# A change to a kernel

A Trainium2 kernel in raw Bass. Each change is traced through the code before it is run; then its result is given, and at the end why.

## The inputs

From the reference program:

~~~python
D_MODEL = 1024
BATCH = 1
SEQ = 256
DEPTH = 1
HEAD_DIM = 64
BLK = 128
A_GROUPS = ((128, 1), (512, 4), (2048, 16))
A_HEADS = 4
B_Q_HEADS = 8
B_KV_HEADS = 2
B_WINDOW = 128
C_HEADS = 4
N_BRANCH = 3
NUM_BUCKETS = 32
MAX_DISTANCE = max(w for w, _ in A_GROUPS)
D_FF = 4 * D_MODEL
CONV_WIDTH = 3
EPS = 1e-6
A_WIDTH = A_HEADS * HEAD_DIM
B_WIDTH = B_Q_HEADS * HEAD_DIM
C_WIDTH = C_HEADS * HEAD_DIM
B_GROUP = B_Q_HEADS // B_KV_HEADS
N_A_GROUP_HEADS = len(A_GROUPS) * A_HEADS
N_BIAS_HEADS = N_A_GROUP_HEADS + B_Q_HEADS
A_QKV_COLS = 3 * N_A_GROUP_HEADS * HEAD_DIM
B_Q_COLS = B_WIDTH
B_KV_COLS = 2 * B_KV_HEADS * HEAD_DIM
C_QKV_COLS = 3 * C_WIDTH
GATE_COLS = N_BRANCH * D_MODEL
OFF_B_Q = A_QKV_COLS
OFF_B_KV = OFF_B_Q + B_Q_COLS
OFF_C = OFF_B_KV + B_KV_COLS
OFF_GATE = OFF_C + C_QKV_COLS
IN_COLS = OFF_GATE + GATE_COLS
SCALE = HEAD_DIM ** -0.5
DEPTH_2 = 2
NA_HEADS = 8
GQA_Q_HEADS = 8
GQA_KV_HEADS = 2
GRID_W = 64
NA_WIN_ROWS = 8
NA_WIN_COLS = 16
def setup_inputs(seed=0):
    out = dict(first_inputs(seed))
    for name, value in second_inputs(seed + 1).items():
        if name != "x":
            out[name + "_2"] = value
    return out
def setup_inputs(seed=0):
    import zlib
    import numpy as np
    out = dict(_drawn_inputs(seed))
    spreads = {}
    factors = {'sinks': 4.972,
     'conv_b': 3.249,
     'norm_mix_2': 8.0,
     'gate_bias_2': 8.0,
     'qk_norm_2': 8.0,
     'na_rpb_2': 6.713,
     'swa_sink_2': 8.0,
     'norm_ffn_2': 8.0}
    for name, (base, spread) in spreads.items():
        noise = np.random.default_rng([zlib.crc32(name.encode()), seed]).standard_normal(out[name].shape)
        drawn = base * np.exp(spread * noise) if base else spread * noise
        out[name] = __import__('jax').numpy.asarray(drawn.astype(out[name].dtype))
    for name, factor in factors.items():
        out[name] = (out[name] * factor).astype(out[name].dtype)
    return out
~~~

## The kernel

This version passes the check below. Parts that the changes do not touch are left out, as marked.

~~~python
# ... lines 1 to 4 stand in the diff
F32 = mybir.dt.float32
F32R = mybir.dt.float32r
BF16 = mybir.dt.bfloat16
U32 = mybir.dt.uint32
ACT = mybir.ActivationFunctionType
ALU = mybir.AluOpType
AX = mybir.AxisListType
P = 128
D = 1024
S = 256
TT = S // P
KC = D // P
HD = 64
SCALE = HD ** -0.5
EPS = 1e-6
NEG = -1e30
LOWEST = -3.0e38
GC = 256
GW = KC * GC
HW = GW // 2
HC = KC // 2
SLOTS = 3
IN_QKV, IN_GATE, BR, WO = 15, 12, 4, 4
FF_BLOCKS = 32
TOK_1 = (6, 7, 8, 14)
G_GATE = IN_QKV
G_BR = IN_QKV + IN_GATE
G_WO = G_BR + BR
G_FF = G_WO + WO
G_LAYER = G_FF + FF_BLOCKS + FF_BLOCKS // 2
L_PROJ, L_GATE, L_PQ = 9, 8, 8
LG_GATE = L_PROJ
LG_BR = LG_GATE + L_GATE
LG_WO = LG_BR + BR
LG_PQ = LG_WO + WO
L_GROUPS = LG_PQ + L_PQ
LAYERS = 2
GROUPS = G_LAYER + LAYERS * L_GROUPS
HALVES, L_HALVES = 2 * GROUPS, 2 * L_GROUPS
F_HALF, L_HALF = 2 * G_FF, 2 * G_LAYER
F_BODY = 6
assert L_HALVES % SLOTS == 0 and F_BODY % SLOTS == 0
A_H, A_G, B_H, C_H = 4, 3, 8, 4
VAR = 4
EW = 384
NB_BUCKETS = 32
WO_ORDER = [(0, 0), (1, 0), (0, 1), (1, 1)] + [(g, h) for g in range(2, WO) for h in range(2)]
WO_HALVES = [2 * g + h for g, h in WO_ORDER]
NQ = 8
QK_HEADS = 3 * NQ + 2
QKW = QK_HEADS * HD
EARLY = 2
ROWS = 4
GRID_W = 64
# ... lines 59 to 63 left out
TOPK = 16
# ... lines 65 to 67 left out
RING = SETS * SET
# ... lines 69 to 72 left out
C_ID, C_TURN, C_BM, C_NB, C_NA, C_SW, C_COS, C_SIN, C_IOTA, C_END = np.cumsum(
# ... lines 74 to 99 left out
        before = self.base + self.n
# ... lines 101 to 107 left out
def build(nc, x_in, wstream, consts, onehot, relb, par1, par2, rpb, experts, out):
    ctx = ExitStack()
    with ctx:
        def sb(name, shape, dt=F32):
            return ctx.enter_context(nc.sbuf_tensor(name, shape, dt))
        def sem(name):
            return ctx.enter_context(nc.semaphore(name))
# ... lines 115 to 120 left out
        CONST = sb("consts", [P, C_END])
# ... lines 122 to 128 left out
        ps = ctx.enter_context(nc.psum_tensor("ps", [P, 8 * 512], F32))
        na_rows = nc.dram_tensor("na_rows", [LAYERS, P, NQ, NA_KK * GRID_W], F32).ap()
        scratch = nc.dram_tensor("bias_rows", [20, VAR * EW], F32).ap()
        def carve(region, at, *shape):
            n = int(np.prod(shape))
            v = region[:, at:at + n]
            if len(shape) > 1:
                names = "abcd"[:len(shape)]
                v = v.rearrange(f"p ({' '.join(names)}) -> p {' '.join(names)}",
                                **dict(zip(names, shape)))
            return v, at + n
        ident = CONST[:, C_ID:C_ID + P]
        turn = CONST[:, C_TURN:C_TURN + P]
        before = CONST[:, C_BM:C_BM + S]
# ... lines 143 to 170 left out
        erow, _ = carve(work, 0, VAR * EW)
        ohot, _ = carve(work, 2056, VAR * EW)
        relb_sb, _ = carve(work, 2056 + VAR * EW, 20)
# ... lines 174 to 176 left out
        va, b0 = carve(arena, b0, TT, NQ * HD)
# ... lines 178 to 180 left out
        qksq = [carve(work, at, TT, (h1 - h0) * HD)[0] for at, (h0, h1) in zip((2560, 8208), QK_PARTS)]
# ... lines 182 to 195 left out
        negm, sums, rsum = ([SMALL[:, at + 8 * turn:at + 8 * turn + 8] for turn in range(2)] for at in (224, 240, 256))
# ... lines 197 to 202 left out
        DIAG, _ = carve(arena, c0 + 5 * TOPK, RING, P)
        junk = HN
        def bank(b, n=1):
            return ps[:, b * 512:(b + n) * 512]
# ... lines 207 to 226 left out
        low_scores, llow_scores = sem("low_scores"), sem("layer_low_scores")
        scores_ready, logits_ready, probs_ready = sem("scores_ready"), sem("logits_ready"), sem("probs_ready")
        pT_ready, pT_taken = sem("pT_ready"), sem("pT_taken")
        lscores_ready, llogits_ready, lprobs_ready = sem("layer_scores_ready"), sem("layer_logits_ready"), sem("layer_probs_ready")
        lpT_ready, lpT_taken = sem("layer_pT_ready"), sem("layer_pT_taken")
# ... lines 232 to 265 left out
        def norm_act(act, nm, src, l, ready=None, between=None, rows=False, first=0, one=None):
            for t in range(TT):
                if t and between:
                    between()
                if ready is not None:
                    act.wait_ge(x_ready, ready + t + 1)
                ins = nc.scalar.activation(junk[:, t, first:], src(t)[:, first:], ACT.Square, accum_out=ssq[:, t:t + 1])
# ... lines 273 to 280 left out
        def norm_dve_rstd(dve, nm, l, split=None):
            if split is not None:
# ... lines 283 to 286 left out
            if split is not None:
# ... lines 288 to 293 left out
        def norm_dve_pre(dve, nm, l, gain_fm, gain_tok, first=None, at=0, split=None):
            norm_dve_rstd(dve, nm, l, split)
            if gain_tok is None:
# ... lines 297 to 301 left out
            if first is not None:
                split_lo(dve, first, at)
            for b in range(4):
                dve.wait_ge(nm.hi, 4 * l + b + 1)
                if gain_fm is None:
                    ins = nc.vector.tensor_tensor(two(FL, b), bank(b), two(FH, b), ALU.subtract)
                else:
                    for c in (2 * b, 2 * b + 1):
                        ins = nc.vector.scalar_tensor_tensor(out=FL[:, c, :], in0=ps[:, c * S:(c + 1) * S], scalar=gain_fm[:, c:c + 1],
                                                             in1=FH[:, c, :], op0=ALU.mult, op1=ALU.subtract)
                ins.then_inc(nm.hT, 1)
            if first is not None:
                for n in range(first + 1, first + SLOTS):
                    split_lo(dve, n, at)
        def norm_act_hi(act, nm, l, gain_fm, first=None, at=0):
            if first is not None:
                split_hi(act, first, at)
            for b in range(4):
                act.wait_ge(nm.xp, 4 * l + b + 1)
                if gain_fm is None:
                    ins = nc.scalar.activation(two(FH, b), bank(b), ACT.Copy)
                else:
                    for c in (2 * b, 2 * b + 1):
                        ins = nc.scalar.activation(FH[:, c, :], ps[:, c * S:(c + 1) * S], ACT.Copy, scale=gain_fm[:, c:c + 1])
                ins.then_inc(nm.hi, 1)
            if first is not None:
                for n in range(first + 1, first + SLOTS):
                    split_hi(act, n, at)
        def keep_warm(pe, turns, b=4):
            with pe.Fori(0, turns):
                for _ in range(4):
                    nc.tensor.matmul(bank(b), ZERO[:, 0:P], ZERO[:, :], start=True, stop=True)
        def norm_pe(pe, nm, l):
            pe.wait_ge(nm.hn, l * TT + TT)
            for b in range(4):
                for c in (2 * b, 2 * b + 1):
                    for t in range(TT):
                        ins = nc.tensor.transpose(ps[:, c * S + t * P:c * S + (t + 1) * P],
# ... lines 340 to 352 left out
        def ff_result(t):
            return ps[:, t * D:(t + 1) * D]
        def split_hi(act, n, at=0):
            per = 0 if isinstance(at, int) else at.landed
            base = 0 if isinstance(at, int) else at.halves
            act.wait_ge(w_landed[n % SLOTS], per + 16 * (n // SLOTS + 1))
            if n >= SLOTS:
                act.wait_ge(half_done, base + n - SLOTS + 1)
            nc.scalar.activation(WH[:, n % SLOTS, :], W[:, n % SLOTS, :], ACT.Copy).then_inc(w_hi, 1)
        def split_lo(dve, n, at=0):
            base = 0 if isinstance(at, int) else at.halves
            dve.wait_ge(w_hi, base + n + 1)
            nc.vector.tensor_tensor(WL[:, n % SLOTS, :], W[:, n % SLOTS, :], WH[:, n % SLOTS, :], ALU.subtract).then_inc(w_lo, 1)
        def split_pe(pe, n, at=0):
            base = 0 if isinstance(at, int) else at.halves
            pe.wait_ge(w_lo, base + n + 1)
            return WH[:, n % SLOTS, :], WL[:, n % SLOTS, :]
        class At:
            def __init__(self, i, halves):
                self.halves, self.landed = i * halves, i * (16 * halves // SLOTS)
        def product(out, stat, mov, start, stop):
            nc.tensor.matmul(out, stat[0], mov[0], start=start, stop=False)
            nc.tensor.matmul(out, stat[0], mov[1], start=False, stop=False)
            return nc.tensor.matmul(out, stat[1], mov[0], start=False, stop=stop)
        def cols(pair, at, n):
            return tuple(x[:, at:at + n] for x in pair)
        def feat(c, at, n):
            return FH[:, c, at:at + n], FL[:, c, at:at + n]
        def group_fm(pe, g, b, at=0, parts=(range(KC),), also=None, done=0):
            for h in range(2):
                w = split_pe(pe, 2 * g + h, at)
                for j, chunks in enumerate(parts):
                    if j == 0 and h < done:
                        continue
                    for c in chunks:
                        if also and h == 0:
                            also(c)
                        ins = product(ps[:, (b + j) * 512 + h * S:(b + j) * 512 + (h + 1) * S], cols(w, c * P, P), feat(c, 0, S),
                                      c == chunks[0], c == chunks[-1])
                ins.then_inc(half_done, 1)
        def half_tok(pe, n, b, h, at=0, also=None):
            if h == 0:
                nc.tensor.matmul(bank(b), ZERO[:, 0:P], ZERO[:, :], start=True, stop=False)
            w = split_pe(pe, n, at)
            for t in range(TT):
                for c in range(h * HC, (h + 1) * HC):
                    if also and t == 0:
                        also(c)
                    ins = product(ps[:, b * 512 + t * GC:b * 512 + (t + 1) * GC], feat(c, t * P, P), cols(w, c % HC * GC, GC),
                                  False, c == KC - 1 and t == TT - 1)
            ins.then_inc(half_done, 1)
        def group_tok(pe, g, b, at=0, also=None):
            for h in range(2):
                half_tok(pe, 2 * g + h, b, h, at, also)
        class Attn:
# ... lines 408 to 414 stand in the diff
                self.kind, self.bias, self.sink = kind, bias, sink
                self.n = len(rows)
                self.wide = width + (sink is not None)
                self.blocks = self.n * width // P
                self.copies = -(-self.blocks // 4)
                self.fills = self.copies + 1
                self.values = fill + self.copies
# ... lines 422 to 443 stand in the diff
                n = fill + f
                if n >= 2:
                    pe.wait_ge(A.pTt, l * A.fills + n - 1)
                for j, src in enumerate(sources[4 * f:4 * f + 4]):
                    ins = nc.tensor.transpose(ps[:, (4 + n % 2) * 512 + j * P:(4 + n % 2) * 512 + (j + 1) * P], src, ident)
                ins.then_inc(A.pTr, 1)
        def transposed_dve(dve, A, fill, count, dst, l, fills=None):
            for f in fills or range(-(-count // 4)):
                n, m = fill + f, min(4, count - 4 * f)
                dve.wait_ge(A.pTr, l * A.fills + n + 1)
                nc.vector.tensor_copy(dst[:, 4 * f * P:(4 * f + m) * P], ps[:, (4 + n % 2) * 512:(4 + n % 2) * 512 + m * P]).then_inc(A.pTt, 1)
        def probs_pe(pe, A, b, fills, l=0):
            per = b.width // P
            pe.wait_ge(A.probs, l * A.batches + b.at + 1)
            transposes_pe(pe, A, b.fill, [b.L[:, r, k * P:(k + 1) * P] for r in range(b.n) for k in range(per)], l, fills)
        def values_pe(pe, A, b, l=0):
            per = b.width // P
            pe.wait_ge(A.pTt, l * A.fills + b.fill + b.copies)
            out = bank(4 + b.values % 2)
            for r, (_, vals) in enumerate(b.rows):
                for k, v in enumerate(vals):
                    ins = nc.tensor.matmul(out[:, r * HD:(r + 1) * HD], PT[:, r * per + k, :], v,
                                           start=k == 0, stop=k == per - 1)
            ins.then_inc(A.pTr, 1)
        def logits_dve(dve, ch, A, b, l=0):
            if b.sink is not None:
                ch.step(nc.vector.tensor_copy(b.L[:, :, b.width:], b.sink.unsqueeze(2)))
            dve.wait_ge(A.scores, l * A.batches + b.at + 1)
            src, dst, bias = b.ps, b.L[:, :, 0:b.width], b.bias
            if len(bias.shape) == 3 and bias.shape[1] != b.n:
                src = ps[:, 0:b.n * b.width].rearrange("p (n w) -> p n w", n=bias.shape[1])
                dst = LG[b.turn][:, 0:b.n * b.width].rearrange("p (n w) -> p n w", n=bias.shape[1])
            ch.link(nc.vector.scalar_tensor_tensor(out=dst, in0=src, scalar=SCALE, in1=bias,
                                                   op0=ALU.mult, op1=ALU.add))
            nc.vector.tensor_reduce(negm[b.turn][:, 0:b.n], b.L, AX.X, ALU.max, negate=True).then_inc(A.logits, 1)
        def probs_act(act, A, b, half, l=0):
            if half == 0:
                act.wait_ge(A.logits, l * A.batches + b.at + 1)
            for r in range(half * b.n // 2, (half + 1) * b.n // 2):
                ins = nc.scalar.activation(b.L[:, r, :], b.L[:, r, :], ACT.Exp, bias=negm[b.turn][:, r:r + 1],
                                           accum_out=sums[b.turn][:, r:r + 1])
            if half:
                ins.then_inc(A.probs, 1)
        def probs_dve(dve, ch, A, b, fills, l=0):
            transposed_dve(dve, A, b.fill, b.blocks, PT.rearrange("p k n -> p (k n)"), l, fills)
            if b.kind == "softmax" and fills[0] == 0:
                ch.step(nc.vector.reciprocal(rsum[b.turn][:, 0:b.n], sums[b.turn][:, 0:b.n]))
        def heads_dve(dve, ch, A, b, l=0):
            n = b.values
            dve.wait_ge(A.pTr, l * A.fills + n + 1)
            dst, src = O[:, b.q, b.col:b.col + b.n * HD], bank(4 + n % 2)[:, 0:b.n * HD]
            if b.kind == "softmax":
                ch.sync()
                nc.vector.tensor_tensor(dst.rearrange("p (n d) -> p n d", n=b.n), src.rearrange("p (n d) -> p n d", n=b.n),
                                        view(rsum[b.turn], [1, b.n], [0, HD]), ALU.mult).then_inc(A.pTt, 1)
# ... lines 499 to 501 left out
        def stick_act(act, A, b):
            act.wait_ge(A.scores, b.at + 1)
            n = b.n * b.width
            nc.scalar.activation(beta[b.turn][:, 0:n], ps[:, 0:n], ACT.Sigmoid, scale=SCALE)
            nc.scalar.activation(keeps[:, b.turn, 0:n], ps[:, 0:n], ACT.Sigmoid, scale=-SCALE).then_inc(A.logits, 1)
        def stick_dve(dve, ch, A, b):
# ... lines 508 to 512 left out
            dve.wait_ge(A.logits, b.at + 1)
            k3 = keeps[:, b.turn, 0:n].rearrange("p (n w) -> p n w", n=b.n)
# ... lines 515 to 520 left out
            b3 = beta[b.turn][:, 0:n].rearrange("p (n w) -> p n w", n=b.n)
# ... lines 522 to 524 left out
        def heads_first(batches):
            batches[-2].values += EARLY
            batches[-1].fill += EARLY
            batches[-1].values += EARLY
        def heads_parts(eng, A, fill, l, fills):
            for f in fills:
                n = fill + f
                src = bank(6 + f if f < EARLY else 4 + n % 2)
                if eng is nc.scalar:
                    eng.wait_ge(A.pTr, l * A.fills + n + 1)
# ... lines 535 to 538 left out
        def turn_heads(pe, A, fill, l, fills):
            tiles = [O[:, t, c * P:(c + 1) * P] for c in range(KC) for t in range(TT)]
            if fills[0] >= EARLY:
                transposes_pe(pe, A, fill, tiles, l, fills)
                return
            for f in fills:
                for j, src in enumerate(tiles[4 * f:4 * f + 4]):
                    ins = nc.tensor.transpose(ps[:, (6 + f) * 512 + j * P:(6 + f) * 512 + (j + 1) * P], src, ident)
                ins.then_inc(A.pTr, 1)
        def early_heads_pe(pe, A, b, taken, l=0):
            pe.wait_ge(*taken)
            pe.wait_ge(A.pTt, l * A.fills + b.fill)
            turn_heads(pe, A, b.fill + b.copies, l, range(EARLY))
        def early_branch_pe(pe, A, b, g0, chunks, l=0, at=0):
            pe.wait_ge(A.pTt, l * A.fills + b.fill + b.copies + EARLY)
            for h in range(2):
                first_branch(pe, 2 * g0 + h, 0, h, chunks, at)
        def first_branch(pe, n, b, h, chunks, at):
            w = split_pe(pe, n, at)
            for c in chunks:
                product(ps[:, b * 512 + h * S:b * 512 + (h + 1) * S], cols(w, c * P, P), feat(c, 0, S), c == chunks[0], c == chunks[-1])
        def branches_pe(pe, A, fill, g0, parts, l=0, at=0):
            pe.wait_ge(A.pTt, l * A.fills + fill + EARLY)
            turn_heads(pe, A, fill, l, range(EARLY, 4))
            first_branch(pe, 2 * g0 + 2, 3, 0, parts[0], at)
            pe.wait_ge(A.pTt, l * A.fills + fill + 4)
            for g in range(BR):
                if g >= 2:
                    pe.wait_ge(br_taken, g - 1 if isinstance(l, int) else l * BR + BR + g - 1)
                group_fm(pe, g0 + g, 3 * (g % 2), at, parts=parts, done=(2, 1, 0, 0)[g])
        def merge_act(act, A, fill, g0, l=0, at=0):
            heads_parts(nc.scalar, A, fill, l, range(EARLY, 4))
            last = 2 * (g0 + BR) - 1
            for n in range(2 * g0, last):
                split_hi(act, n + SLOTS, at)
            act.wait_ge(half_done, (0 if isinstance(at, int) else at.halves) + last + 1)
            for g in range(BR):
                if g == BR - 1:
                    split_hi(act, last + SLOTS, at)
                act.wait_ge(merged, g + 1 if isinstance(l, int) else l * BR + BR + g + 1)
                nc.scalar.activation(two(FH, g), two(MT, g), ACT.Copy).then_inc(mt_hi, 1)
        def merge_dve(dve, ch, A, fill, g0, n_br, gates, l=0, at=0):
            heads_parts(nc.vector, A, fill, l, range(EARLY, 4))
            dve.wait_ge(*gates)
            done = 0 if isinstance(l, int) else l * BR + BR
            def merge(g):
                base = 0 if isinstance(at, int) else at.halves
                dve.wait_ge(half_done, base + 2 * (g0 + g) + 2)
                b = 3 * (g % 2)
                dst = two(MT, g)
                tmp = PT.rearrange("p k n -> p (k n)")[:, (g % 2) * 1024:(g % 2) * 1024 + (n_br - 1) * 512]
                for j in range(n_br):
                    ins = nc.vector.tensor_tensor(dst if j == 0 else tmp[:, (j - 1) * 512:j * 512], bank(b + j),
                                                  two(GT[:, KC * j:KC * (j + 1), :], g), ALU.mult)
                    if j < n_br - 1:
                        ch.step(ins)
                ins.then_inc(br_taken, 1)
                dve.wait_ge(br_taken, done + g + 1)
                ch.sync()
                for j in range(1, n_br):
                    ins = nc.vector.tensor_tensor(dst, dst, tmp[:, (j - 1) * 512:j * 512], ALU.add)
                    if j < n_br - 1:
                        ch.link(ins)
                ins.then_inc(merged, 1)
            def lower(g):
                dve.wait_ge(mt_hi, done + g + 1)
                nc.vector.tensor_tensor(two(FL, g), two(MT, g), two(FH, g), ALU.subtract).then_inc(mt_lo, 1)
            for g in range(BR):
                split_lo(dve, 2 * (g0 + g) + SLOTS, at)
                if g < BR - 1:
                    split_lo(dve, 2 * (g0 + g) + 1 + SLOTS, at)
                else:
                    for e in range(BR - 1):
                        lower(e)
                merge(g)
            split_lo(dve, 2 * (g0 + BR) - 1 + SLOTS, at)
            lower(BR - 1)
        def wo_pe(pe, gates, g0, l=0, at=0):
            done = 0 if isinstance(l, int) else l * BR + BR
            for n, (g, h) in enumerate(WO_ORDER):
                if g < 2:
                    pe.wait_ge(*gates)
                elif h == 0:
                    pe.wait_ge(wo_taken, g - 1 if isinstance(l, int) else l * (WO - 1) + WO + g - 1)
                half_tok(pe, 2 * g0 + n, 6 + g % 2, h, at,
# ... lines 624 to 630 stand in the diff
        def add1(**kw):
            batches1.append(Batch(len(batches1), sum(b.fills for b in batches1), **kw))
        def half(tile3, c, h, sl):
            return tile3[HD * h:HD * (h + 1), c, sl]
        def rows_a(heads, q):
            rows = []
            for h in heads:
                hs = [(g * A_H + h) for g in range(A_G)]
                rows.append(([(half(aqT, j // 2, j % 2, slice(q * P, (q + 1) * P)),
                               half(akT, j // 2, j % 2, slice(0, (q + 1) * P))) for j in hs],
                             [av[:, k, j * HD:(j + 1) * HD] for j in hs for k in range(q + 1)]))
            return rows
        a_blocks = biasA.rearrange("p h g w -> p (h g) w")
        add1(rows=rows_a(range(4), 0), width=3 * P, q=0, col=0, kind="softmax", bias=a_blocks[:, :, P:S])
        for h in (0, 2):
            add1(rows=rows_a((h, h + 1), 1), width=3 * S, q=1, col=h * HD, kind="softmax",
                 bias=a_blocks[:, 3 * h:3 * h + 6, :])
        for q in range(TT):
            rows = [([(half(bqT, h % 4, h // 4, slice(q * P, (q + 1) * P)),
                       bkT[HD * (h // 4):HD * (h // 4 + 1), 0:(q + 1) * P])],
                     [bv[:, k, HD * (h // 4):HD * (h // 4 + 1)] for k in range(q + 1)]) for h in range(B_H)]
            add1(rows=rows, width=(q + 1) * P, q=q, col=A_H * HD, kind="softmax",
                 bias=biasB[:, :, (1 - q) * P:S], sink=PAR[:, P_SK:P_SK + B_H])
        for q in range(TT):
            rows = [([(half(cqT, h // 2, h % 2, slice(q * P, (q + 1) * P)),
                       half(ckT, h // 2, h % 2, slice(0, (q + 1) * P)))],
                     [cv[:, k, h * HD:(h + 1) * HD] for k in range(q + 1)]) for h in range(C_H)]
# ... lines 658 to 663 stand in the diff
            order = []
            for b in batches[1:]:
                order += [("S", b)] + ([("V", batches[b.at - 2])] if b.at > 1 else []) + turned(batches[b.at - 1])
            return order
        def last_steps(batches):
            b, last = batches[-2:]
            return [("O", b), ("V", b), ("T", last, range(last.copies)), ("P", b), ("V", last)]
        order1 = ["G"] * 9 + ["B", "G", ("S", batches1[0]), "G", "G"] + attention(batches1)
        order1 += ["G"] * (IN_QKV + IN_GATE - order1.count("G")) + last_steps(batches1)
        assert order1.count("G") == IN_QKV + IN_GATE
        QK_FILLS = (4, 3)
        qk_fill = (0, QK_FILLS[0])
        batches2 = []
        for kind in range(2):
            for q in range(TT):
                rows = []
                for h in range(NQ):
                    if kind == 0:
                        c, k, part = h // 2, 4 + h // 2, h % 2
                        vals = [va[:, t, h * HD:(h + 1) * HD] for t in range(TT)]
                    else:
                        c, k, part = 8 + h % 4, 12, h // 4
                        vals = [vb[:, t, HD * part:HD * (part + 1)] for t in range(TT)]
                    rows.append(([(half(qkT, c, part, slice(q * P, (q + 1) * P)), half(qkT, k, part, slice(0, S)))], vals))
                if kind == 0:
                    bias, sink = naB[:, :, (2 - 2 * q) * GRID_W:(2 - 2 * q) * GRID_W + S], None
                else:
                    bias = view(CONST[:, C_SW + q * S:C_SW + q * S + S], [0, NQ], [1, S])
                    sink = PAR[:, Q_SK:Q_SK + NQ]
                batches2.append(Batch(len(batches2), sum(QK_FILLS) + sum(b.fills for b in batches2), rows=rows, width=S, q=q,
                                      col=kind * NQ * HD, kind="softmax", bias=bias, sink=sink))
# ... lines 695 to 701 stand in the diff
        assert order2.count("G") == L_PROJ + L_GATE
        N2 = L_PROJ + L_GATE + L_PQ
        block = ctx.enter_context(nc.Block())
        @block.sync
        def _(sp):
            sp.dma_start(X[:, :, :], x_in.rearrange("(t p) d -> p t d", p=P)).then_inc(x_loaded, 16)
            sp.dma_start(CONST[:, :], consts).then_inc(const_loaded, 16)
            for n in range(SLOTS):
                sp.dma_start(W[:, n, :], wstream[n]).then_inc(w_landed[n], 16)
            whole = (HALVES - SLOTS) // SLOTS
            with sp.Fori(0, whole) as k:
                for s in range(SLOTS):
                    sp.wait_ge(w_lo, k * SLOTS + s + 1)
                    sp.dma_start(W[:, s, :], wstream[k * SLOTS + SLOTS + s]).then_inc(w_landed[s], 16)
            for n in range(SLOTS + whole * SLOTS, HALVES):
                sp.wait_ge(w_lo, n - SLOTS + 1)
                sp.dma_start(W[:, n % SLOTS, :], wstream[n]).then_inc(w_landed[n % SLOTS], 16)
            sp.wait_ge(x_ready, 2 * TT + 3 * LAYERS)
            sp.dma_start(out.rearrange("(t p) d -> p t d", p=P), X[:, :, :]).then_inc(out_stored, 16)
            sp.wait_ge(out_stored, 16)
        @block.gpsimd
        def _(pool):
            nc.gpsimd.memset(ZERO[:, :], 0.0)
            nc.gpsimd.memset(lbase, 0.0).then_inc(zeroed, 1)
            for l in range(LAYERS):
                for r in range(2):
                    for h in range(NQ):
                        pool.wait_ge(half_done, F_HALF + 2 + 2 * ((l * 2 + r) * NQ + h))
                        at = ((l * NQ + h) * RPB_R + 5 - r) * GRID_W * RPB_PAD + GRID_W - 1
                        pool.dma_start(na_rows[l, r * GRID_W:(r + 1) * GRID_W, h, :].rearrange("p (k n) -> p k n", k=NA_KK),
                                       bass.AP(tensor=rpb.tensor, offset=at, ap=[[RPB_PAD - 1, GRID_W], [GRID_W * RPB_PAD, NA_KK], [1, GRID_W]])).then_inc(na_stored, 16)
            pool.wait_ge(const_loaded, 16)
            with pool.Fori(0, LAYERS) as l:
                wait_alone(pool, qk_normed, l + 1, pool_passed)
                q4 = QK[:, :, 2 * NQ * HD:].rearrange("p t (h s d) -> p t h s d", s=2, d=32)
                x1, x2 = q4[:, :, :, 0, :], q4[:, :, :, 1, :]
                cos = view(CONST[:, C_COS:C_COS + 1], [32, TT], [0, 10], [1, 32])
                sin = view(CONST[:, C_SIN:C_SIN + 1], [32, TT], [0, 10], [1, 32])
                r4 = [rots[j // 2][:, j % 2, :].rearrange("p (t h d) -> p t h d", t=TT, h=10) for j in range(4)]
                for j, (a, c) in enumerate(((x1, cos), (x2, sin), (x1, sin), (x2, cos))):
                    nc.gpsimd.tensor_tensor(r4[j], a, c, ALU.mult).then_inc(turned_parts, 1)
                wait_alone(pool, turned_parts, l * 4 + 4, pool_passed)
                nc.gpsimd.tensor_tensor(x1, r4[0], r4[1], ALU.subtract).then_inc(qk_ready, 1)
                nc.gpsimd.tensor_tensor(x2, r4[2], r4[3], ALU.add).then_inc(qk_ready, 1)
                with pool.Fori(0, STEPS // 2) as i:
                    for b in range(2):
                        wait_alone(pool, routed, l * ROUTES + i * 2 + b + 1, pool_passed)
                        for c in range(PASSES):
                            use = l * USES + i * (2 * PASSES) + b * PASSES + c
                            for q in range(SETS):
                                if (b, c, q) == (0, 0, 1):
                                    for n in range(L_HALF + L_HALVES - SLOTS, L_HALF + L_HALVES):
                                        wait_alone(pool, w_landed[n % SLOTS], At(l, L_HALVES).landed + 16 * (n // SLOTS + 1), pool_passed)
# ... lines 755 to 760 left out
        def _(pe):
# ... lines 762 to 774 left out
            for what in order1:
                if what == "G":
# ... lines 777 to 779 left out
                    if g == 11:
                        b = (6 + g % 2) * 512
                        for h in range(2):
                            w = split_pe(pe, 2 * g + h)
                            for t in range(h * TT + 1 - h):
                                for c in range(KC):
                                    out = ps[:, b:b + S] if h == 0 else ps[:, b + S + t * P:b + S + (t + 1) * P]
                                    k = feat(c, 0, S) if h == 0 else feat(c, t * P, P)
                                    stat, mov = (cols(w, c * P, P), k) if h == 0 else (k, cols(w, c * P, P))
                                    ins = product(out, stat, mov, c == 0, c == KC - 1)
# ... lines 790 to 795 left out
                elif what == "B":
                    pe.wait_ge(bias_loaded, 64)
                    for n in range(BIAS_FILLS):
                        if n >= 4:
                            pe.wait_ge(bias_taken, n - 3)
                        nc.tensor.matmul(bank(n % 4), turn, hank[:, n * 512:(n + 1) * 512], start=True, stop=True).then_inc(bias_turned, 1)
                    pe.wait_ge(bias_taken, BIAS_FILLS)
                elif what[0] == "S":
                    b = what[1]
                    pe.wait_ge(proj_taken, 9 if b.at < 3 else 12 if b.at < 5 else 15)
                    scores_pe(pe, AT1, b)
                elif what[0] == "T":
                    probs_pe(pe, AT1, what[1], what[2])
                elif what[0] == "O":
                    early_heads_pe(pe, AT1, what[1], (proj_taken, IN_QKV + IN_GATE))
                elif what[0] == "P":
                    early_branch_pe(pe, AT1, what[1], G_BR, PARTS1[0])
                else:
                    values_pe(pe, AT1, what[1])
            branches_pe(pe, AT1, fill_o1, G_BR, PARTS1)
# ... lines 816 to 818 left out
            def down(n, at, gated, last):
                for j in range(2):
                    pe.wait_ge(ff_gated, gated + j + 1)
                    w = split_pe(pe, n + j, at)
                    for t in range(TT):
                        for h in range(2):
                            ins = product(bank(2 * t + h), cols((FGH[:, j, :], FGL[:, j, :]), t * P, P), cols(w, h * 512, 512),
                                          False, last and j == 1)
# ... lines 827 to 839 left out
            with pe.Fori(0, LAYERS) as l:
# ... lines 841 to 844 left out
                for what in order2:
# ... lines 846 to 851 left out
                    elif what[0] == "Q":
                        part = what[1]
                        h0, h1 = QK_PARTS[part]
                        pe.wait_ge(qk_ready, l * 3 + 2 * part + 1)
                        transposes_pe(pe, AT2, qk_fill[part], [QK[:, t, c * P:(c + 1) * P] for c in range(h0 // 2, h1 // 2) for t in range(TT)],
                                      l, what[2])
                    elif what[0] == "S":
                        part = what[1].at // TT
                        pe.wait_ge(lpT_taken, l * L_FILLS + qk_fill[part] + QK_FILLS[part])
                        scores_pe(pe, AT2, what[1], l)
                    elif what[0] == "T":
                        pe.wait_ge(lproj_taken, l * N2 + L_PROJ)
                        probs_pe(pe, AT2, what[1], what[2], l)
                    elif what[0] == "O":
                        early_heads_pe(pe, AT2, what[1], (lproj_taken, l * N2 + L_PROJ + L_GATE), l)
                    elif what[0] == "P":
                        early_branch_pe(pe, AT2, what[1], G_LAYER + LG_BR, PARTS2[0], l, at)
                    else:
                        values_pe(pe, AT2, what[1], l)
                branches_pe(pe, AT2, fill_o2, G_LAYER + LG_BR, PARTS2, l, at)
# ... lines 872 to 874 left out
                def key_scores(h):
# ... lines 876 to 878 left out
                    for t in range(TT):
                        for s in range(2):
                            ins = nc.tensor.matmul(ps[:, (4 + h % 2) * 512 + (t * 2 + s) * NKEY:(4 + h % 2) * 512 + (t * 2 + s + 1) * NKEY],
# ... lines 882 to 908 left out
        def _(act):
# ... lines 910 to 922 left out
            norm_act_hi(act, n_attn, 0, PAR[:, P_G1:P_G1 + KC], first=0)
# ... lines 924 to 957 left out
            for what in order1:
                if what == "G":
                    split_hi(act, 2 * g + SLOTS)
                    if due:
                        probs_act(act, AT1, *due.pop(0))
# ... lines 963 to 967 left out
                elif what[0] == "S":
                    for b, half in due:
                        probs_act(act, AT1, b, half)
                    due = []
                    stick_act(act, AT1, what[1])
                elif what[0] == "O":
                    heads_parts(nc.scalar, AT1, what[1].fill + what[1].copies, 0, range(EARLY))
            gates_act(3 * KC, (proj_taken, IN_QKV + IN_GATE))
            merge_act(act, AT1, fill_o1, G_BR)
# ... lines 977 to 981 left out
            norm_act(act, n_post, unnormed, 0, first=EARLY_D)
            norm_act(act, n_ffn, stream, 0, ready=0, rows=True)
            norm_act_hi(act, n_ffn, 0, PAR[:, P_G2:P_G2 + KC])
            def ff_init_act(j, cvw, done):
                act.wait_ge(half_done, done)
# ... lines 987 to 1003 left out
            with act.Fori(0, FF_BLOCKS // 2 - 1) as i:
                at = At(i, F_BODY)
                split_hi(act, F_HALF + 6, at)
                for j in range(2):
# ... lines 1008 to 1011 left out
                    ff_init_act(j, taps, at.halves + F_HALF + 6 + 2 * j)
# ... lines 1013 to 1019 left out
            with act.Fori(0, LAYERS) as l:
# ... lines 1021 to 1028 left out
                norm_act_hi(act, n_mix, l, PAR[:, Q_G:Q_G + KC], first=L_HALF, at=at)
                def take2(g):
                    act.wait_ge(half_done, at.halves + L_HALF + 2 * g + 2)
# ... lines 1032 to 1044 left out
                    for part, last in enumerate((3, 6)):
                        h0, h1 = QK_PARTS[part]
                        if g == last:
                            act.wait_ge(lproj_taken, l * N2 + last + 1)
                            nc.scalar.activation(qksq[part], QK[:, :, h0 * HD:h1 * HD], ACT.Square).then_inc(qksq_ready, 1)
                        elif g == last + 1:
                            act.wait_ge(qkvar_ready, l * 2 + part + 1)
                            nc.scalar.activation(hrstd[part], hssq[part], ACT.Sqrt).then_inc(qkstd_ready, 1)
                g, due = 0, []
                for what in order2:
                    if what == "G":
                        split_hi(act, L_HALF + 2 * g + SLOTS, at)
                        if due:
                            probs_act(act, AT2, *due.pop(0), l)
# ... lines 1059 to 1063 left out
                    elif what[0] == "O":
                        heads_parts(nc.scalar, AT2, what[1].fill + what[1].copies, l, range(EARLY))
                gates_act(2 * KC, (lproj_taken, l * N2 + L_PROJ + L_GATE))
                merge_act(act, AT2, fill_o2, G_LAYER + LG_BR, l, at)
# ... lines 1068 to 1072 left out
                norm_act(act, n_peer, stream, l, first=EARLY_D)
# ... lines 1074 to 1081 left out
                for j in range(L_PQ):
# ... lines 1083 to 1085 left out
                    act.wait_ge(half_done, at.halves + L_HALF + 2 * (LG_PQ + j) + 2)
# ... lines 1087 to 1115 left out
        def _(dve):
            ch = Chain(dve, dve_step)
            dve.wait_ge(x_loaded, 16)
            norm_dve_pre(dve, n_attn, 0, PAR[:, P_G1:P_G1 + KC], None, first=0)
# ... lines 1120 to 1128 left out
            for what in order1:
# ... lines 1130 to 1133 left out
                if what == "G":
# ... lines 1135 to 1137 left out
                    if stick:
                        stick_dve(dve, ch, AT1, stick)
# ... lines 1140 to 1142 left out
                elif what[0] == "T":
                    probs_dve(dve, ch, AT1, what[1], what[2])
                elif what[0] == "V":
                    heads_dve(dve, ch, AT1, what[1])
                elif what[0] == "O":
                    heads_parts(nc.vector, AT1, what[1].fill + what[1].copies, 0, range(EARLY))
                elif what[0] == "P":
                    pass
                elif what[1].kind == "softmax":
                    logits_dve(dve, ch, AT1, what[1])
                else:
                    stick = what[1]
            merge_dve(dve, ch, AT1, fill_o1, G_BR, 3, (gates_on, 1))
# ... lines 1156 to 1197 left out
            with ch.loop(FF_BLOCKS // 2 - 1, 4) as i:
# ... lines 1199 to 1208 left out
                for j in range(2):
                    dve.wait_ge(half_done, at.halves + F_HALF + 9 + j)
# ... lines 1211 to 1219 left out
            with dve.Fori(0, LAYERS) as l:
                dve.wait_ge(x_ready, l * 3 + 2 * TT)
                at = At(l, L_HALVES)
                norm_dve_pre(dve, n_mix, l, PAR[:, Q_G:Q_G + KC], None, first=L_HALF, at=at)
# ... lines 1224 to 1230 left out
                def heads_var(part):
                    dve.wait_ge(qksq_ready, l * 2 + part + 1)
                    ch.link(nc.vector.tensor_reduce(hssq[part], qksq[part].rearrange("p t (h d) -> p (t h) d", d=HD), AX.X, ALU.add))
                    nc.vector.tensor_scalar(hssq[part], hssq[part], 1.0 / HD, EPS, ALU.mult, ALU.add).then_inc(qkvar_ready, 1)
                def heads_normed(part):
                    h0, h1 = QK_PARTS[part]
                    n = h1 - h0
                    dve.wait_ge(qkstd_ready, l * 2 + part + 1)
                    ch.link(nc.vector.reciprocal(hrstd[part], hrstd[part]))
                    qk = QK[:, :, h0 * HD:h1 * HD]
                    qk4 = qk.rearrange("p t (h d) -> p t h d", d=HD)
                    ch.link(nc.vector.tensor_tensor(qk4, qk4, view(hrstd[part], [n, TT], [1, n], [0, HD]), ALU.mult))
                    return nc.vector.tensor_tensor(qk, qk, view(PAR[:, Q_QKN + h0 * HD:Q_QKN + h1 * HD], [0, TT], [1, n * HD]), ALU.mult)
                g, later = 0, []
                for what in order2:
# ... lines 1246 to 1261 left out
                    elif what[0] == "S":
                        logits_dve(dve, ch, AT2, what[1], l)
                    elif what[0] == "Q":
                        h0, h1 = QK_PARTS[what[1]]
                        transposed_dve(dve, AT2, qk_fill[what[1]], h1 - h0, qkT[:, h0 // 2:h1 // 2, :].rearrange("p c n -> p (c n)"), l, what[2])
                    elif what[0] == "T":
                        probs_dve(dve, ch, AT2, what[1], what[2], l)
                    elif what[0] == "O":
                        heads_parts(nc.vector, AT2, what[1].fill + what[1].copies, l, range(EARLY))
                    elif what[0] == "V":
                        heads_dve(dve, ch, AT2, what[1], l)
                merge_dve(dve, ch, AT2, fill_o2, G_LAYER + LG_BR, 2, (gates_on, l + 2), l, at)
                for g in range(WO):
                    los(LG_WO + g)
                    dve.wait_ge(half_done, at.halves + L_HALF + 2 * LG_WO + wo_done(g))
# ... lines 1277 to 1281 left out
                def route(k, b):
                    rc = Chain(dve, route_step)
                    def top16(vals, best, where):
                        rc.link(nc.vector.max(best[:, 0:8], vals))
                        rc.link(nc.vector.max_index(where[:, 0:8], best[:, 0:8], vals))
                        rc.link(nc.vector.match_replace(vals, best[:, 0:8], vals, LOWEST))
                        rc.link(nc.vector.max(best[:, 8:16], vals))
                        rc.step(nc.vector.max_index(where[:, 8:16], best[:, 8:16], vals))
# ... lines 1290 to 1301 left out
                    def indices():
# ... lines 1303 to 1306 left out
                        both = tuple((j, eq, eq.rearrange("p (k a) -> p k a", a=TOPK)) for j, eq in enumerate((eqA, eqB)))
# ... lines 1308 to 1329 left out
                for part, halves in zip(route(0, 0), (1, 2, 2, 3, L_HALVES)):
                    part()
                    for n in range(nxt, min(nxt + halves, L_HALVES)):
                        split_lo(dve, L_HALF + n, at)
                    nxt += halves
# ... lines 1335 to 1364 left out
                for t in range(TT):
                    dve.wait_ge(acc_ready, l * TT + t + 1)
                    nc.vector.tensor_tensor(X[:, t, :], X[:, t, :], ps[:, 2 * t * 512:(2 * t + 2) * 512], ALU.add).then_inc(x_ready, 1)
# ... lines 1368 to 1376 left out
def shape_constants():
# ... lines 1378 to 1399 left out
    for v, (step, limit) in enumerate(((1, 128), (4, 512), (16, 2048), (1, 127))):
# ... lines 1401 to 1405 left out
def pack(w, tok=()):
    n = w.shape[1] // GC
# ... lines 1408 to 1415 left out
def lay_out(i):
# ... lines 1417 to 1419 left out
    bq = w[:, 2304:2816].reshape(D, 8, HD)[:, pairs].reshape(D, 512)
# ... lines 1421 to 1429 left out
    for l in range(LAYERS):
        w = i["w_in_2"][l]
        qb = w[:, 1536:2048].reshape(D, 8, HD)[:, pairs].reshape(D, 512)
# ... lines 1433 to 1436 left out
        qkn = cat([np.broadcast_to(n[j], (c, HD)).reshape(-1) for j, c in ((0, 8), (1, 8), (2, 8), (3, 2))])
        par2.append(cat([by_feature(i["norm_mix_2"][l]), by_feature(i["gate_bias_2"][l].reshape(-1)), rows_on_all(i["swa_sink_2"][l]),
# ... lines 1439 to 1441 left out
        rpb.append(np.broadcast_to(padded[:, :, None, :], (NQ, RPB_R, GRID_W, RPB_PAD)))
# ... lines 1443 to 1454 left out
def kernel(**inputs):
    import concourse.bacc as bacc
    from concourse.bass_utils import run_bass_kernel_spmd as run
# ... lines 1458 to 1460 left out
    for name, a in laid.items():
        arrays["in_" + name] = np.ascontiguousarray(a, dtype=np.float32)
        args.append(nc.dram_tensor("in_" + name, a.shape, F32, kind="ExternalInput").ap())
# ... lines 1464 to 1466 left out
~~~

## The check

Each version is built for the chip and then run in the instruction-level simulator with its race detector on. The run must end, and the outputs must be finite and agree with the reference within bounds. A version can fail by a data race, a semaphore race, a deadlock, NaN or inf, wrong values, a read of memory that it has not written, or a refusal by the build. The simulator fills memory that was never written with NaN and refuses most reads of bytes that still belong to an earlier tile. The race detector takes semaphore waits and drains, with what follows from them, as order. Queue order serves between TensorE's matmuls and transposes, except in the row-tile case below; on another engine it does not order a compute instruction's write after an earlier compute instruction's read, whatever the distance. It also counts as data races, when nothing orders them, two engines on one PSUM bank and 32-partition quadrant, reads included; two matmuls from different row tiles of one tiling mode into one bank and quadrant; and two Pool instructions in which different Q7 cores both read or both write the same 16 partitions, the cores being counted from each operand's start partition. A wait on an engine's compute instruction covers its earlier compute instructions. Most reads of SBUF or PSUM bytes last written under another tensor's name are refused, padding included.

## Change 1, to the kernel above

~~~diff
--- before.py
+++ after.py
@@ -1,4 +1,5 @@
 from contextlib import ExitStack, contextmanager
+from itertools import product as product_of, zip_longest
 import numpy as np
 import concourse.bass as bass
 from concourse import mybir
@@ -408,7 +409,12 @@
             def __init__(self, low, scores, logits, probs, pTr, pTt, batches, fills):
                 self.low, self.scores, self.logits, self.probs = low, scores, logits, probs
                 self.pTr, self.pTt = pTr, pTt
-                self.batches, self.fills = batches, fills
+                self.batches, self.fills = len(batches), fills
+                self.lows = 0
+                for b in batches:
+                    b.turns = turns_of(b)
+                    self.lows += len(b.turns) - 1
+                    b.low = self.lows
         class Batch:
             def __init__(self, at, fill, rows, width, q, col, kind, bias=None, sink=None):
                 self.at, self.fill, self.rows, self.width, self.q, self.col = at, fill, rows, width, q, col
@@ -422,22 +428,30 @@
                 self.turn = at % 2
                 self.L = LG[self.turn][:, 0:self.n * self.wide].rearrange("p (n w) -> p n w", n=self.n)
                 self.ps = ps[:, 0:self.n * width].rearrange("p (n w) -> p n w", n=self.n)
-        def scores_pe(pe, A, b, l=0):
-            if b.at:
-                pe.wait_ge(A.logits, l * A.batches + b.at)
+        def turns_of(b):
             places = []
             for r, (pieces, _) in enumerate(b.rows):
                 at = r * b.width
                 for q, k in pieces:
                     places.append((q.base_partition(), at, q, k))
                     at += k.shape[-1]
-            for part in (0, HD):
-                for p, at, q, k in places:
-                    if p == part:
-                        ins = nc.tensor.matmul(ps[:, at:at + k.shape[-1]], q, k, start=True, stop=True)
-                if part == 0:
+            plans = []
+            for side in product_of((0, HD), repeat=4):
+                first = [x for x in places if side[x[1] // 512] == x[0]]
+                turns = [t for t in (first, [x for x in places if side[x[1] // 512] != x[0]]) if t]
+                halves = [[[x for x in t if x[0] == p] for p in (0, HD)] for t in turns]
+                plans.append((sum(max(len(low), len(high)) for low, high in halves), len(halves), halves))
+            best = min(plans, key=lambda plan: plan[:2])
+            return [[x for pair in zip_longest(low, high) for x in pair if x] for low, high in best[2]]
+        def scores_pe(pe, A, b, l=0):
+            if b.at:
+                pe.wait_ge(A.logits, l * A.batches + b.at)
+            for turn, places in enumerate(b.turns):
+                if turn:
                     ins.then_inc(A.low, 1)
-                    pe.wait_ge(A.low, l * A.batches + b.at + 1)
+                    pe.wait_ge(A.low, l * A.lows + b.low)
+                for _, at, q, k in places:
+                    ins = nc.tensor.matmul(ps[:, at:at + k.shape[-1]], q, k, start=True, stop=True)
             ins.then_inc(A.scores, 1)
         def transposes_pe(pe, A, fill, sources, l, fills=None):
             for f in fills or range(-(-len(sources) // 4)):
@@ -624,7 +638,6 @@
                          also=(lambda c: c % 2 or pe.wait_ge(mt_lo, done + c // 2 + 1)) if g == 0 else None)
         def wo_done(g):
             return WO_ORDER.index((g, 1)) + 1
-        AT1 = Attn(low_scores, scores_ready, logits_ready, probs_ready, pT_ready, pT_taken, 7, 0)
         PARTS1 = range(0, 2), range(2, 6), range(6, 8)
         PARTS2 = range(0, 4), range(4, 8)
         batches1 = []
@@ -658,6 +671,7 @@
             add1(rows=rows, width=(q + 1) * P, q=q, col=(A_H + B_H) * HD, kind="stick")
         fill_o1 = sum(b.fills for b in batches1)
         heads_first(batches1)
+        AT1 = Attn(low_scores, scores_ready, logits_ready, probs_ready, pT_ready, pT_taken, batches1, 0)
         def turned(b):
             return ["G", ("T", b, range(0, min(2, b.copies)))] + (["G", ("T", b, range(2, b.copies))] if b.copies > 2 else ["G"])
         def attention(batches):
@@ -695,7 +709,7 @@
         fill_o2 = sum(QK_FILLS) + sum(b.fills for b in batches2)
         heads_first(batches2)
         L_FILLS = fill_o2 + 4
-        AT2 = Attn(llow_scores, lscores_ready, llogits_ready, lprobs_ready, lpT_ready, lpT_taken, 4, L_FILLS)
+        AT2 = Attn(llow_scores, lscores_ready, llogits_ready, lprobs_ready, lpT_ready, lpT_taken, batches2, L_FILLS)
         order2 = ["G"] * (L_PROJ - 2) + [("Q", 0, range(0, 2)), "G", ("Q", 0, range(2, 4)), "G",
                                          ("S", batches2[0]), "G", "G", ("Q", 1, range(0, 2)), ("Q", 1, range(2, 3))]
         order2 += attention(batches2) + last_steps(batches2)
~~~

### Trace

1. Hunks in order.
 - Import: `product as product_of, zip_longest`.
 - `Attn.__init__`: takes the batch list, sets `batches = len(batches)`, a cumulative `lows`, and `b.turns` and `b.low` per batch.
 - `turns_of` and `scores_pe`: new matmul order into PSUM banks 0 to 3, and new increments and thresholds on `low_scores` and `layer_low_scores`.
 - `AT1` is built later, after `heads_first(batches1)`.
 - `AT2` gets `batches2` in place of 4.

2. Names. `build` has its own `product(out, stat, mov, start, stop)`; the import is aliased, so it is not shadowed. `turn` as a loop variable is local to `scores_pe`, so the `turn` slice of `CONST` used by "B" stays intact. `b.turns` is distinct from `b.turn`, which selects `LG[b.turn]`. `turns_of` is defined before either `Attn(...)` call executes. Between the old and new places of `AT1`, the printed code (`add1`, `rows_a`, `Batch`, `heads_first`) does not use it. `A.batches` is still 7 and 4: five softmax batches (1 + 2 + 2) plus two stick batches, and 2 × 2.

3. Does a piece cross a bank, so that `x[1] // 512` misjudges it? Batch A q=0 has 128-wide pieces at multiples of 128. Batch A q=1 has 256-wide pieces at multiples of 256. B and C have 128 or 256 widths at their own multiples, and layer batches have 256. None crosses 512. The highest end is 8 × 256 = 2048, bank index 3, and `repeat=4` gives `side` indices 0 to 3.

4. The planner. `first` holds, for each bank, only the places whose base partition equals `side[bank]`; the second list holds the rest, which for that bank is the other base. So no turn puts two row tiles into one bank. Every place is in exactly one list, and an empty list is filtered. `zip_longest` pads with None, dropped by `if x`; real entries are nonempty tuples, so none is lost. The key `plan[:2]` is two integers, so `min` never compares access patterns.

5. By hand for batch 0 (A, q=0). Row h has base 64·(h % 2), since j = 4g + h. Starts: row 0 at 0, 128, 256; row 1 at 384, 512, 640; row 2 at 768, 896, 1024; row 3 at 1152, 1280, 1408. Bank 0 has three at base 0 and one at 64; bank 1 two and two; bank 2 one at 0 and three at 64. Two turns are needed. One best plan has side (0, 0, 64): the first turn has five at base 0 and three at 64, the second has one and three. Each bank sees one row tile per turn.

6. The remaining counts.
 - Batches 1 and 2 (width 768, two rows): bank 1 holds the piece at 512 from the even row and at 768 from the odd one, so two turns.
 - Batch 3 (B, q=0): heads 0 to 3 fill bank 0 at base 0, heads 4 to 7 bank 1 at base 64, so one turn.
 - Batch 4: banks 0 and 1 at base 0, banks 2 and 3 at base 64, so one turn.
 - Batch 5: four alternating bases in bank 0, two turns.
 - Batch 6: two bases in each of banks 0 and 1, two turns.
 
 `b.low` is therefore 1, 2, 3, 3, 3, 4, 5 and `lows` is 5. For the layers, kind 0 gives two turns each (1, 2) and kind 1 one turn each (2, 2), so `lows` is 2.

7. Semaphore run. Turn index 1 does `ins.then_inc(A.low, 1)` on the last matmul of turn 0, then waits `l * A.lows + b.low`. Batch 0 increments to 1 and waits 1; batch 2 reaches 3 and waits 3; batches 3 and 4 do neither; batch 5 reaches 4 and waits 4; batch 6 reaches 5. Layer l=0 waits 1 and 2; l=1 waits 2 + 1 = 3 and 2 + 2 = 4, against totals 3 and 4. The single incrementer precedes its own wait on the PE, so there is neither a hang nor a wait another increment could satisfy. Were the old `l * A.batches` kept, layer 1 would stall at 5; it was replaced. Uses of these semaphores in the left-out lines are not known.

8. Is the wait enough when turn 0 mixes row tiles? Its last matmul may be at base 64 while a base-0 matmul went just before it. The Trainium skill's tensor engine page states that matmuls start and end in program order, packed row tiles included, and the check says a wait on an engine's compute instruction covers its earlier compute instructions. So turn 1's switch of tile in any bank follows every matmul of turn 0.

9. Are two row tiles at once into different banks allowed? Under the skill's page on PSUM, only the same bank is forbidden to different row tiles, and its row-tiling recipe gives each row its own bank. Step 4 establishes that separation. Within one bank and turn the matmuls share a row tile, so queue order serves there.

10. One-turn batches drop the mid-batch wait. What separates batch 2's last matmuls from batch 3's first, which may sit on another tile in bank 0 or 1? `pe.wait_ge(A.logits, l * A.batches + b.at)` with b.at = 3 needs batch 2's logits. DVE raises that after `dve.wait_ge(A.scores, ...)`, on a reduce linked behind the PSUM read. Batch 2's scores increment sits on its final matmul, covering all. For batch 6, `stick_act` reads after `A.scores`, and its increment on the second sigmoid covers the first, so batch 5's bank 0 is free.

11. Batch 0 has no logits wait, and base-64 matmuls now go without the former low wait ahead of them. Earlier writers of banks 0 to 3: "B" ends with `pe.wait_ge(bias_taken, BIAS_FILLS)`. The projections' token form uses `6 + g % 2`, as far as printed. In the layer, batch 0 waits for `lpT_taken` at `qk_fill[0] + 4`, downstream of projections that needed the normalised features, hence the norm transposes' readers. Those earlier printed matmuls contract over 128 partitions, another tiling mode. The exact bank lines of the layer's projections are left out.

12. Values. Each matmul is `start=True, stop=True` on its own columns. Clearing a bank's written bits with a later start does not alter data, and nothing accumulates here, so reordering changes no number. Operands `q` and `k` keep equal base partitions (B: `h // 4` on both). Operand readiness still rests on `proj_taken` 9, 12, 15 ahead of `scores_pe`, covering both tiles.

13. Forecast. The riskiest new access is a base-64 matmul beside a base-0 one in flight; `side[x[1] // 512] == x[0]` keeps them in separate banks, and `pe.wait_ge(A.low, l * A.lows + b.low)` orders the swap. No fault was found in the printed lines; what risk remains lies in the left-out ones. The version should pass.

Verdict before the run: it passes the check (chance of passing: 91 in 100).

### Result

The version passed the check. It also gave the right result on a Trainium2 chip.

## Why change 1 passed

A near version failed with a data race:

~~~text
PsumBankConflict: PSUM bank conflict (core 0): PE WRITE(ps) and the earlier PE WRITE(ps) both use PSUM bank 0, partitions 0-31, and nothing orders them: the earlier instruction is PE instruction #532 and engine PE is only synchronized with PE instructions through #481. PSUM collision: two Tensor Engine matmuls from different row tiles (stationary operands at SBUF partitions 0 and 64, tiling mode 64x128) write the same PSUM bank quadrant (partitions 0-127 and 0-127) without ordering. The PE array runs different row tiles of one tiling mode concurrently; on trn2 this is NRT error 1004 (PSUM_COLLISION) at 4 or more fp32 columns per matmul and silently wrong sums at 1-2 columns.
[cut]
~~~

From that version to this one (the hunks that bear on the fault; one other is left out):

~~~diff
--- before.py
+++ after.py
@@ -412,5 +413,6 @@
                 self.lows = 0
                 for b in batches:
-                    self.lows += in_turns(places_of(b)) is None
+                    b.turns = turns_of(b)
+                    self.lows += len(b.turns) - 1
                     b.low = self.lows
         class Batch:
@@ -427,16 +429,5 @@
                 self.L = LG[self.turn][:, 0:self.n * self.wide].rearrange("p (n w) -> p n w", n=self.n)
                 self.ps = ps[:, 0:self.n * width].rearrange("p (n w) -> p n w", n=self.n)
-        def in_turns(places):
-            def go_on(done, rest):
-                if not rest:
-                    return done
-                for n, (p, at, _, _) in enumerate(rest):
-                    if not done or p != done[-1][0] and at // 512 != done[-1][1] // 512:
-                        found = go_on(done + [rest[n]], rest[:n] + rest[n + 1:])
-                        if found:
-                            return found
-                return None
-            return go_on([], places)
-        def places_of(b):
+        def turns_of(b):
             places = []
             for r, (pieces, _) in enumerate(b.rows):
@@ -445,15 +436,21 @@
                     places.append((q.base_partition(), at, q, k))
                     at += k.shape[-1]
-            return places
+            plans = []
+            for side in product_of((0, HD), repeat=4):
+                first = [x for x in places if side[x[1] // 512] == x[0]]
+                turns = [t for t in (first, [x for x in places if side[x[1] // 512] != x[0]]) if t]
+                halves = [[[x for x in t if x[0] == p] for p in (0, HD)] for t in turns]
+                plans.append((sum(max(len(low), len(high)) for low, high in halves), len(halves), halves))
+            best = min(plans, key=lambda plan: plan[:2])
+            return [[x for pair in zip_longest(low, high) for x in pair if x] for low, high in best[2]]
         def scores_pe(pe, A, b, l=0):
             if b.at:
                 pe.wait_ge(A.logits, l * A.batches + b.at)
-            places, last = places_of(b), 0
-            order = in_turns(places)
-            for p, at, q, k in order or sorted(places, key=lambda place: place[0]):
-                if not order and p and not last:
+            for turn, places in enumerate(b.turns):
+                if turn:
                     ins.then_inc(A.low, 1)
                     pe.wait_ge(A.low, l * A.lows + b.low)
-                ins, last = nc.tensor.matmul(ps[:, at:at + k.shape[-1]], q, k, start=True, stop=True), p
+                for _, at, q, k in places:
+                    ins = nc.tensor.matmul(ps[:, at:at + k.shape[-1]], q, k, start=True, stop=True)
             ins.then_inc(A.scores, 1)
         def transposes_pe(pe, A, fill, sources, l, fills=None):
~~~

The easiest place to break was two row tiles meeting in one PSUM bank. In `turns_of`, `side[x[1] // 512] == x[0]` allows one base partition per bank in the first turn; the complement takes the other base. Within a turn, bases 0 and 64 may run side by side, but only in different banks. When a bank changes tile, `ins.then_inc(A.low, 1)` and `pe.wait_ge(A.low, l * A.lows + b.low)` come between. The increment sits on the turn's last matmul, and a wait on it covers the earlier ones.

The near version's `in_turns` compared a place only with its predecessor: `p != done[-1][0] and at // 512 != done[-1][1] // 512`. If it found an order, `if not order and p and not last` skipped the wait. Its rule allows heads 0, 3, 4, 1 of a kind 0 layer batch: banks 0, 1, 2, 0 at bases 0, 64, 0, 64. Neighbours differ, yet heads 0 and 1 share bank 0. The message reports that pattern: bank 0, stationary operands at 0 and 64, the earlier write #532, PE synchronized only through #481. It names no batch. The sorted branch waits on `A.low` before its first base-64 matmul, so within a batch only an order from `in_turns` leaves such a pair unordered, and the waits between batches are the same in the version that passed.

The deciding rule is in the check, the message and the Trainium skill's PSUM page: different row tiles of one tiling mode in one bank and quadrant need synchronization; queue order does not serve.

The trace in hindsight. Step 4 decided it, with steps 7 and 8 for the swap between turns. The recount agrees: batch 0 splits 3/1, 2/2 and 1/3 over banks 0 to 2; `b.low` runs 1, 2, 3, 3, 3, 4, 5; the layers give 1, 2, 2, 2. Step 11 rested partly on left-out lines, namely the banks of the layer's projections, and step 7 left open other uses of the low semaphores. The clean simulator run settles that neither raised a race or hang there; the chip run gave the right result.

To carry over. When matmuls from different row tiles are interleaved without waits, compare each one with every earlier unsynchronized matmul in the same PSUM bank and quadrant, not only with its neighbour, and recount the semaphore thresholds for batches that no longer increment.
